# A change to a kernel

A Trainium2 kernel in raw Bass. Each change is traced through the code before it is run; then its result is given, and at the end why.

## The inputs

From the reference program:

~~~python
D_MODEL = 1024
BATCH = 1
SEQ = 1024
DEPTH = 2
N_A = DEPTH // 2
N_B = DEPTH - N_A
RET_HEADS = 4
RET_QK_DIM = D_MODEL // RET_HEADS
RET_V_DIM = 2 * D_MODEL // RET_HEADS
RET_CHUNK = 128
ROPE_BASE = 10000.0
RET_IN_WIDTH = 2 * RET_HEADS * RET_QK_DIM + 2 * RET_HEADS * RET_V_DIM
FOX_HEADS = 16
FOX_HEAD_DIM = D_MODEL // FOX_HEADS
Q_BLOCK = 128
FORGET_BIAS_CENTER = 2.0
D_FF = 4 * D_MODEL
EPS = 1e-6
MAX_POS_OFFSET = 4096
kernel_name = "yoco_retention_forgetting_attention_adaln"
_drawn_inputs = setup_inputs
def setup_inputs(seed: int = 0) -> dict:
    key = jax.random.key(seed)
    ks = jax.random.split(key, 24)
    f32 = jnp.float32
    D = D_MODEL
    def w(k, shape, fan_in, s=1.0):
        return jax.random.normal(k, shape, f32) * (s * fan_in ** -0.5)
    def gain(k, shape):
        return 1.0 + 0.02 * jax.random.normal(k, shape, f32)
    x = jax.random.normal(ks[0], (BATCH, SEQ, D), f32)
    c = jax.random.normal(ks[1], (BATCH, D), f32)
    offset = jax.random.randint(ks[2], (BATCH, 1), 0, MAX_POS_OFFSET, dtype=jnp.int32)
    positions = offset + jnp.arange(SEQ, dtype=jnp.int32)[None, :]
    return {
        "x": x,
        "c": c,
        "positions": positions,
        "norm_mix_gain": gain(ks[3], (DEPTH, D)),
        "norm_mlp_gain": gain(ks[4], (DEPTH, D)),
        "w_ada": w(ks[5], (DEPTH, D, 6 * D), D, 0.5),
        "b_ada": 0.02 * jax.random.normal(ks[6], (DEPTH, 6 * D), f32),
        "w_mlp_in": w(ks[7], (DEPTH, D, D_FF), D),
        "w_mlp_out": w(ks[8], (DEPTH, D_FF, D), D_FF),
        "ret_w_in": w(ks[9], (N_A, D, RET_IN_WIDTH), D),
        "ret_norm_gain": gain(ks[10], (N_A, RET_HEADS, RET_V_DIM)),
        "ret_w_out": w(ks[11], (N_A, RET_HEADS * RET_V_DIM, D), RET_HEADS * RET_V_DIM),
        "kv_norm_gain": gain(ks[12], (D,)),
        "kv_w_ada": w(ks[13], (D, 2 * D), D, 0.5),
        "kv_b_ada": 0.02 * jax.random.normal(ks[14], (2 * D,), f32),
        "kv_w": w(ks[15], (D, 2 * D + FOX_HEADS), D),
        "forget_bias": FORGET_BIAS_CENTER + 0.1 * jax.random.normal(ks[16], (FOX_HEADS,), f32),
        "k_norm_gain": gain(ks[17], (FOX_HEAD_DIM,)),
        "fox_w_in": w(ks[18], (N_B, D, 2 * D), D),
        "q_norm_gain": gain(ks[19], (N_B, FOX_HEAD_DIM)),
        "fox_w_out": w(ks[20], (N_B, D, D), D),
    }
def setup_inputs(seed=0):
    import zlib
    import numpy as np
    out = dict(_drawn_inputs(seed))
    spreads = {}
    factors = {'norm_mix_gain': 7.494,
     'norm_mlp_gain': 4.746,
     'ret_norm_gain': 8.0,
     'kv_norm_gain': 31.413,
     'kv_b_ada': 8.0,
     'forget_bias': 8.0,
     'k_norm_gain': 32.922,
     'q_norm_gain': 32.906}
    for name, (base, spread) in spreads.items():
        noise = np.random.default_rng([zlib.crc32(name.encode()), seed]).standard_normal(out[name].shape)
        drawn = base * np.exp(spread * noise) if base else spread * noise
        out[name] = __import__('jax').numpy.asarray(drawn.astype(out[name].dtype))
    for name, factor in factors.items():
        out[name] = (out[name] * factor).astype(out[name].dtype)
    return out
~~~

## The kernel

This version passes the check below. Parts that the changes do not touch are left out, as marked.

~~~python
from contextlib import ExitStack
import numpy as np
import concourse.bass as bass
from concourse import mybir
ALU = mybir.AluOpType
ACT = mybir.ActivationFunctionType
AX = mybir.AxisListType
F32 = mybir.dt.float32
F32R = mybir.dt.float32r
BF16 = mybir.dt.bfloat16
I32 = mybir.dt.int32
P = 128
D = 1024
S = 1024
KT = D // P
HALF = 512
D_FF = 4 * D
RET_HEADS = 4
RET_DK = D // RET_HEADS
RET_DV = 2 * D // RET_HEADS
VT = RET_DV // P
FOX_HEADS = 16
# ... lines 23 to 30 left out
W_FOX = 80
W_MLP1 = 84
A_QK, A_V, A_G, A_MLP0 = 8, 24, 40, 56
A_FK, A_FV, A_FF, A_FQ, A_OG, A_MLP1, A_OUT = 88, 96, 104, 105, 113, 121, 153
D_RET, D_MLP0, D_FOX, D_MLP1, D_END = 0, 32, 96, 112, 176
Z_RET, Z_MLP0, Z_FOX, Z_MLP1 = 0, 32, 64, 80
ZR_MLP1 = 64
E_QK, E_V, E_G, E_FK, E_FV, E_FQ, E_OG = 16, 80, 80, 144, 176, 176, 208
T_V, T_FK, T_FV, T_FQ = 16, 144, 144, 208
ADA0, ADA1, ADAKV = 0, 48, 96
class Tally:
    def __init__(self, sem):
        self.sem, self.n, self.run = sem, 0, 0
    def add(self, ins):
        ins.then_inc(self.sem, 1)
        self.n += 1
        return self.now()
    def now(self):
        return self.run + self.n
    def loop(self, i, per):
        self.start, self.per = self.n, per
        self.run = i * per
    def end(self, trips):
        assert self.n - self.start == self.per, (self.n - self.start, self.per)
        self.n = self.start + self.per * trips
        self.run = 0
def build(nc, x, vec_a, vec_b, forget_bias, positions, w_ada, kv_w_ada, w_mlp_in, w_mlp_out, ret_w_in,
          ret_w_out, kv_w, fox_w_in, fox_w_out, ret_decay, out):
    with ExitStack() as ctx:
        def sem(name):
            return ctx.enter_context(nc.semaphore(name))
# ... lines 62 to 72 left out
        (h_hi, h_lo), (rq, rk, rv, rg, rdec, rs), (fq, fk, fv, fog, pt1, probs_short), (out_stage,) = region(
            64 * 1024,
            [("h_hi", [P, KT, S], F32R), ("h_lo", [P, KT, S], F32R)],
            [("rq", [P, 2, S], F32), ("rk", [P, 2, S], F32), ("rv", [P, 8, RET_DV], F32),
             ("rg", [P, VT, S], F32), ("rdec", [P, S], F32), ("rs", [P, 2, HALF], F32)],
            [("fq", [P, 2, 2, S], F32), ("fk", [P, 2, 2, S], F32), ("fv", [P, 2, 8, P], F32),
             ("fog", [P, S], F32), ("pt1", [P, 8, HALF], F32), ("probs_short", [P, 2, HALF], F32)],
            [("out_stage", [P, 8, S], F32)])
        (z_hi, z_lo), (stage, cosT, sinT), (_, wf_hi, wf_lo) = region(
            32 * 1024,
            [("z_hi", [P, 4, S], F32R), ("z_lo", [P, 4, S], F32R)],
            [("stage", [P, 6, S], F32), ("cosT", [P, S], F32), ("sinT", [P, S], F32)],
            [("under_stage", [P, 6, S], F32), ("wf_hi", [P, KT, P], F32R), ("wf_lo", [P, KT, P], F32R)])
        w_raw = sb("w_raw", [P, 2, 2048])
        w_hi = sb("w_hi", [P, 2, 2048], F32R)
        w_lo = sb("w_lo", [P, 2, 2048], F32R)
        misc = sb("misc", [P, 5, S])
# ... lines 90 to 93 left out
        one_col = sb("one_col", [P, 1])
# ... lines 95 to 113 left out
        y_ret = misc[:, 0:2, :].rearrange("p a (b n) -> p (a b) n", n=HALF)
        y_sq = misc[:, 2, :].rearrange("p (b n) -> p b n", n=HALF)
# ... lines 116 to 121 left out
        MIX0_G, MLP_G, KV_G, RET_G, C_AT, KG, QG, FREQ = 0, 16, 32, 40, 56, 64, 65, 66
        ps = ctx.enter_context(nc.psum_tensor("ps", [P, 4, 2, HALF], F32))
        pair = [ps[:, b, :, :].rearrange("p a n -> p (a n)") for b in range(4)]
        bank = [ps[:, b // 2, b % 2, :] for b in range(8)]
        ada_ps = bank[6]
# ... lines 127 to 129 left out
        qk_s = scratch("qk_s", (16, P, S))
        g_s = scratch("g_s", (16, P, S))
        v_s = scratch("v_s", (S, 2 * D))
        fk_s = scratch("fk_s", (8, P, S))
        fq_s = scratch("fq_s", (8, P, S))
        og_s = scratch("og_s", (8, P, S))
        fv_s = scratch("fv_s", (S, D))
        fc_s = scratch("fc_s", (2, FOX_HEADS, 2, S))
        const_step, const_ready = sem("const_step"), sem("const_ready")
        small_loaded, pos_loaded, wf_loaded = sem("small_loaded"), sem("pos_loaded"), sem("wf_loaded")
        stage_dma = [sem(f"stage_dma{i}") for i in range(8)]
        w_loaded = [sem(f"w_loaded{i}") for i in range(2)]
        ada_loaded = [sem(f"ada_loaded{i}") for i in range(2)]
        hi_done, lo_done = sem("hi_done"), sem("lo_done")
        w_begun = sem("w_begun")
        a_full, a_free = sem("a_full"), sem("a_free")
        d_full, d_free = sem("d_full"), sem("d_free")
        sq_ready, sq_used, stat_full = sem("sq_ready"), sem("sq_used"), sem("stat_full")
# ... lines 148 to 154 stand in the diff
        rot_done = sem("rot_done")
        t_full, t_copied = sem("t_full"), sem("t_copied")
        hsq_ready, hsum_full = sem("hsq_ready"), sem("hsum_full")
# ... lines 158 to 170 stand in the diff
        logit_full, max_done, exp_done, inv_done, norm_done = (
            [sem(f"{length}_{what}") for length in ("short", "long")]
            for what in ("logit_full", "max_done", "exp_done", "inv_done", "norm_done"))
        pt_full, pt_copied = sem("pt_full"), sem("pt_copied")
        pv_full, pv_read = sem("pv_full"), sem("pv_read")
        out_done = sem("out_done")
        blocks = [(hf, b, max(P * b, HALF * hf), HALF * (hf + 1) - max(P * b, HALF * hf))
# ... lines 178 to 182 left out
        def logit_ps(n):
            return bank[6] if n % 2 == 0 else pair[n // 2 % 2]
        def pt_ps(n):
            return bank[5] if n % 2 == 0 else pair[2]
# ... lines 187 to 190 left out
        def in_part(t, slot, u, k):
            return t[:, slot, k * 256 + u * P:k * 256 + (u + 1) * P]
        def out_part(t, slot, m, k):
            return t[:, slot, k * 512 + m * P:k * 512 + (m + 1) * P]
# ... lines 195 to 202 left out
        def _(sp):
# ... lines 204 to 206 left out
            def load_pair(p, slot, src, first=False):
                if not first:
                    sp.wait_ge(lo_done, p - 1)
                dst = w_raw[:, slot, :].rearrange("p (k m) -> p k m", k=src.shape[1])
                sp.dma_start(dst, src).then_inc(w_loaded[slot], 16)
            def in_pair(w, col):
                return in_w(w)[:, :, bass.ds(col, 256)]
            def out_pair(w, row, j):
                rows = w[bass.ds(row, 512), :].rearrange("(k p) n -> p k n", p=P)
# ... lines 216 to 251 left out
            sp.dma_start(wf_raw[:], in_w(kv_w)[:, :, 2 * D:2 * D + FOX_HEADS]).then_inc(wf_loaded, 16)
# ... lines 253 to 265 left out
        def _(pool):
# ... lines 267 to 275 left out
            for t in range(8):
                pool.dma_start(xin[t], x[t * P:(t + 1) * P, :]).then_inc(stage_dma[t], 16)
# ... lines 278 to 282 left out
            def spill(slot, dst, waited, value):
                wait_run(waited, value)
                pool.dma_start(dst, stage[:, slot, :]).then_inc(stage_dma[slot], 16)
            def v_tiles(dst, unit):
                return dst.rearrange("(b p) n -> p b n", p=P)[:, :, bass.ds(unit * P, P)]
            def spill_v(slot, dst, value):
                wait_run(t_copied, value)
                pool.dma_start(dst, stage[:, slot, :].rearrange("p (b n) -> p b n", n=P))\
                    .then_inc(stage_dma[slot], 16)
            def sum_squares(a):
                for k in range(1, 6):
# ... lines 294 to 297 left out
                    nc.gpsimd.tensor_tensor(rstd[:], before, squared(a)[:, k % 2, :], ALU.add).then_inc(sq_used, 1)
            sum_squares(0)
            with pool.Fori(0, 4) as i:
                for j in range(4):
                    spill(j, qk_s[bass.ds(i * 4 + j, 1)].rearrange("a p n -> p (a n)"),
                          rot_done, i * 2 + (j // 2 + 1))
            with pool.Fori(0, 4) as i:
                for j in range(4):
                    spill_v(T_SLOT + j % 2, v_tiles(v_s, i * 4 + j), i * 4 + (j + 1))
            for j in range(4):
                pool.wait_ge(stage_dma[j], E_G)
            for j in range(2):
                pool.wait_ge(stage_dma[T_SLOT + j], T_FK)
            with pool.Fori(0, 4) as i:
                for j in range(4):
                    spill(j, g_s[bass.ds(i * 4 + j, 1)].rearrange("a p n -> p (a n)"),
# ... lines 314 to 327 stand in the diff
            load_head(0)
            for j in range(4):
                pool.wait_ge(stage_dma[j], E_FK)
            load_gate(0)
            with pool.Fori(1, RET_HEADS) as h:
                wait_run(att_done, h)
# ... lines 334 to 338 left out
            with pool.Fori(0, 2) as i:
                for j in range(4):
                    spill(j, fk_s[bass.ds(i * 4 + j, 1)].rearrange("a p n -> p (a n)"),
# ... lines 342 to 345 left out
            pool.wait_ge(f_cum, 2)
            for side, rows in enumerate(((0, 2), (2, 1))):
                for n, row in enumerate(rows):
                    pool.dma_start(fc_s[side, :, n, :], misc[0:FOX_HEADS, row, :]).then_inc(f_saved, 16)
            with pool.Fori(0, 2) as i:
                for j in range(4):
                    spill(j, fq_s[bass.ds(i * 4 + j, 1)].rearrange("a p n -> p (a n)"),
                          hn_done, i * 4 + (8 + j + 3))
            for j in range(4):
                pool.wait_ge(stage_dma[j], E_OG)
            with pool.Fori(0, 2) as i:
                for j in range(4):
                    spill(j, og_s[bass.ds(i * 4 + j, 1)].rearrange("a p n -> p (a n)"),
                          a_free, i * 4 + (A_OG + j + 1))
            for j in range(2):
                pool.wait_ge(stage_dma[T_SLOT + j], T_FQ)
# ... lines 362 to 377 stand in the diff
            load_fox(0, 0)
            load_fox(1, 1)
            for j in range(4):
                pool.wait_ge(stage_dma[j], E_OG + 32)
            load_og(0)
            with pool.Fori(0, 3) as i:
                for par in range(2):
                    wait_run(pv_read, i * 8 + (par * 4 + 6))
                    load_og(i + i + (par + 1))
                    wait_run(pv_full, i * 8 + (par * 4 + 4))
                    load_fox(i * 2 + (par + 2), par)
            pool.wait_ge(pv_read, 30)
            load_og(7)
# ... lines 391 to 397 stand in the diff
                    act.wait_ge(w_begun, p)
                nc.scalar.activation(w_hi[:, slot, :], w_raw[:, slot, :], ACT.Copy).then_inc(hi_done, 1)
            def squares(a, ready):
                for k in range(KT):
# ... lines 402 to 404 left out
                    nc.scalar.activation(squared(a)[:, k % 2, :], xT[:, k, :], ACT.Square)\
                      .then_inc(sq_ready, 1)
            def root(a):
                act.wait_ge(stat_full, a + 1)
# ... lines 409 to 415 stand in the diff
                    if k >= 2:
                        act.wait_ge(h_lo_done, 8 * b + k - 1)
                    nc.scalar.activation(stage[:, 2 + k % 2, :], stage[:, k % 2, :], ACT.Identity,
# ... lines 419 to 424 stand in the diff
                act.wait_ge(stage_dma[j], slot_free)
                nc.scalar.activation(stage[:, j, :], a_pair(job, j), func).then_inc(a_free, 1)
            def a_pair(job, j):
                base = job if isinstance(job, int) else job_parity
# ... lines 429 to 431 left out
            for f in range(KT):
                act.wait_ge(a_full, f + 1)
                nc.scalar.activation(xT[:, f, :], pair[f % 2], ACT.Copy).then_inc(a_free, 1)
            squares(0, lambda k: (a_free, k + 1))
            prep(0, 0, first=True)
            act.wait_ge(angle_ready, 2)
            nc.scalar.activation(sinT[:], sinT[:], ACT.Sin).then_inc(trig_done, 1)
            nc.scalar.activation(cosT[:], cosT[:], ACT.Sin, scale=-1.0, bias=float(np.pi / 2)).then_inc(trig_done, 1)
            root(0)
            h_high(0, ADA0)
            def in_phase(trips, w_base, a_base, slot_base, per_body, func=ACT.Copy, first=False):
                nonlocal job_parity
                job_parity = a_base
                with act.Fori(0, trips) as i:
                    for j in range(4):
                        if j % 2 == 0:
                            prep(i * 2 + (w_base + j // 2 + 1), (j // 2 + 1) % 2,
                                 first=False)
# ... lines 450 to 452 left out
            in_phase(4, W_V, A_V, E_V, 0)
            in_phase(4, W_G, A_G, E_G, 16, ACT.Silu)
            with act.Fori(0, RET_HEADS) as h:
                def y_out(hf):
# ... lines 457 to 469 stand in the diff
                    act.wait_ge(yvar_ready, h * 2 + (hf + 1))
                    nc.scalar.activation(rstd_ret, rstd_ret, ACT.Exp, scale=-0.5).then_inc(yrstd_done, 1)
                    for v in range(VT):
                        act.wait_ge(z_ready, h * 8 + (4 * hf + v + 1))
                        nc.scalar.activation(z_hi[:, v, hf * HALF:(hf + 1) * HALF], z_ret[:, v % 2, :], ACT.Copy)\
# ... lines 475 to 479 left out
            def mlp(trips, w_base, a_base, ready_base, last=False):
                def slice_(s, fin=False):
                    for j in range(4):
                        if j % 2 == 0:
                            prep(s * 4 + (w_base + j // 2 + 1), (j // 2 + 1) % 2)
                        act.wait_ge(a_full, s * 4 + (a_base + j + 1))
# ... lines 486 to 489 left out
                        nc.scalar.activation(z_hi[:, j, :], relu_out[:, j % 2, :], ACT.Square)\
                          .then_inc(z_hi_done, 1)
                    prep(s * 4 + (w_base + 3), 1)
# ... lines 493 to 502 left out
            def head_norm_phase(trips, w_base, a_base, slot_base, u_base):
                def evac_head(i, j):
                    act.wait_ge(a_full, i * 4 + (a_base + j + 1))
                    act.wait_ge(stage_dma[j], i * 16 + slot_base)
                    nc.scalar.activation(stage[:, j, :], pair[(a_base + j) % 2], ACT.Copy).then_inc(a_free, 1)
# ... lines 508 to 512 left out
                def head_root(i, j):
# ... lines 514 to 517 left out
                    nc.scalar.activation(t, t, ACT.Exp, scale=-0.5).then_inc(hrstd_done, 1)
                with act.Fori(0, trips) as i:
                    prep(i * 2 + (w_base + 1), 1)
# ... lines 521 to 523 left out
                    prep(i * 2 + (w_base + 2), 0)
# ... lines 525 to 532 left out
            squares(2, lambda k: (d_free, D_FOX - 8 + k + 2))
            root(2)
            h_high(2, ADAKV)
            head_norm_phase(2, W_FK, A_FK, E_FK, 0)
            in_phase(2, W_FV, A_FV, E_FV, 0)
            act.wait_ge(wf_zero, 2)
            act.wait_ge(wf_loaded, 16)
            nc.scalar.activation(wf_hi[:, :, 0:FOX_HEADS], wf_raw[:], ACT.Copy).then_inc(wf_hi_done, 1)
# ... lines 541 to 554 stand in the diff
            in_phase(2, W_OG, A_OG, E_OG, 16, ACT.Sigmoid)
            def pt_copy(pr16, n):
                blk = fox_steps[n][1]
                dst = (pt0, pt1)[blk // 4][:, 0:blk + 1, (blk % 4) * P:(blk % 4 + 1) * P]
                act.wait_ge(pt_full, pr16 + (n + 1))
                nc.scalar.activation(dst, pt_ps(n).rearrange("p (b n) -> p b n", n=P)[:, 0:blk + 1, :], ACT.Copy)\
                  .then_inc(pt_copied, 1)
            with act.Fori(0, 2) as g:
                with act.Fori(0, 2) as pp:
                    for par in range(2):
                        pr16 = g * 64 + pp * 32 + par * 16
                        def exps(n):
                            w = P * (fox_steps[n][1] + 1)
                            act.wait_ge(max_done[n % 2], g * 32 + pp * 16 + (par * 8 + n // 2 + 1))
                            nc.scalar.activation(probs(n)[:, 0:w], logit_ps(n)[:, 0:w], ACT.Exp,
# ... lines 570 to 580 left out
                        for hf in range(2):
                            act.wait_ge(pv_read, g * 16 + pp * 8 + (4 * par + hf + 5))
                            nc.scalar.activation(
                                z_hi[:, bass.ds(pp * 2 + par, 1), hf * HALF:(hf + 1) * HALF]
                                .rearrange("p a n -> p (a n)"),
                                y_fox[:, hf * HALF:(hf + 1) * HALF], ACT.Copy).then_inc(z_hi_done, 1)
# ... lines 587 to 592 left out
            for t in range(8):
                act.wait_ge(a_full, A_OUT + t + 1)
                nc.scalar.activation(out_stage[:, t, :], pair[(A_OUT + t) % 2], ACT.Copy).then_inc(a_free, 1)
        @block.vector
        def _(dve):
            step = Tally(dve_step)
            TT, TS, STT = nc.vector.tensor_tensor, nc.vector.tensor_scalar, nc.vector.scalar_tensor_tensor
            def chain(ins):
                step.add(ins)
                dve.wait_ge(dve_step, step.now())
            def prep(p, slot):
                dve.wait_ge(hi_done, p + 1)
                TT(w_lo[:, slot, :], w_raw[:, slot, :], w_hi[:, slot, :].bitcast(F32), ALU.subtract)\
                    .then_inc(lo_done, 1)
# ... lines 607 to 615 left out
            def ada_columns(chunk):
                dve.wait_ge(ada_ps_done, chunk + 1)
                cols = bass.ds(chunk * 8, 8)
                TT(ada[:, cols], ada_ps[:, 0:8], bias_a[:, cols], ALU.add).then_inc(ada_read, 1)
            def modulation(b, scale_at, gain_at):
                STT(out=mod[:, b, :], in0=ada[:, scale_at:scale_at + KT], scalar=1.0,
                    in1=vec[:, gain_at:gain_at + KT], op0=ALU.add, op1=ALU.mult).then_inc(mod_done, 1)
# ... lines 623 to 633 left out
            nc.vector.memset(one_col[:], 1.0).then_inc(d_free, 1)
# ... lines 635 to 641 left out
            nc.vector.tensor_copy(bias_a[:], bank[7][:, 0:112]).then_inc(vec_sb, 1)
            nc.vector.tensor_copy(vec[:], bank[7][:, 128:195]).then_inc(vec_sb, 1)
# ... lines 644 to 656 left out
            dve.wait_ge(a_full, 8)
# ... lines 658 to 679 left out
            def rotary(unit, j):
# ... lines 681 to 688 left out
                TT(x2, x2, t1, ALU.add).then_inc(rot_done, 1)
# ... lines 690 to 699 left out
            def v_copy(n, j, slot_free):
                dve.wait_ge(t_full, n + (j + 1))
                dve.wait_ge(stage_dma[T_SLOT + j % 2], slot_free)
# ... lines 703 to 719 left out
            def add_job(job, m, gate, src=None):
                dve.wait_ge(d_full, job + (m + 1))
                STT(out=xT[:, m, :], in0=pair[2 + m % 2] if src is None else src, scalar=ada[:, gate + m:gate + m + 1],
                    in1=xT[:, m, :], op0=ALU.mult, op1=ALU.add).then_inc(d_free, 1)
            dve.wait_ge(ada_read, 14)
            with dve.Fori(0, RET_HEADS) as h:
# ... lines 726 to 732 left out
                def z(hf, v):
                    cols = slice(hf * HALF, (hf + 1) * HALF)
                    if v == 0:
                        dve.wait_ge(ret_g_loaded, h * 16 + 16)
                    dve.wait_ge(y_copied, h * 8 + (4 * hf + v + 1))
                    if hf or v >= 2:
                        dve.wait_ge(z_lo_done, h * 8 + (4 * hf + v - 1))
                    STT(out=z_ret[:, v % 2, :], in0=y_ret[:, v, :], scalar=gain_now[:, v:v + 1],
                        in1=rg[:, v, cols], op0=ALU.mult, op1=ALU.mult).then_inc(y_used, 1)
# ... lines 742 to 744 left out
                def z_low(hf, v):
                    cols = slice(hf * HALF, (hf + 1) * HALF)
                    n = h * 8 + (4 * hf + v + 1)
                    dve.wait_ge(z_hi_done, n)
                    TT(z_lo[:, v, cols], z_ret[:, v % 2, :], z_hi[:, v, cols].bitcast(F32), ALU.subtract)\
                        .then_inc(z_lo_done, 1)
                def add_squares(hf, v):
                    dve.wait_ge(y_squared, h * 8 + (4 * hf + v + 1))
# ... lines 753 to 755 left out
                    TT(y_acc, before, y_sq[:, v % 2, :], ALU.add).then_inc(ysq_added, 1)
# ... lines 757 to 780 left out
            def mlp(trips, w_base, a_base, d_base, z_base, ready_base, gate, last=False):
                def slice_(s, fin=False):
                    def low(j):
                        dve.wait_ge(z_hi_done, s * 4 + (z_base + j + 1))
                        dve.wait_ge(z_ready, s * 4 + (ready_base + j + 1))
                        TT(z_lo[:, j, :], sq_out[:, j % 2, :], z_hi[:, j, :].bitcast(F32), ALU.subtract)\
                            .then_inc(z_lo_done, 1)
                    for j in range(4):
# ... lines 789 to 791 left out
                        dve.wait_ge(z_lo_done, s * 4 + (z_base + j - 1))
# ... lines 793 to 805 left out
            def norm(a, b, scale_at, gain_at):
                modulation(b, scale_at, gain_at)
                if a is not None:
                    dve.wait_ge(rstd_done, a + 1)
                normed(b)
            norm(1, 1, ADA0 + 32, MLP_G)
            mlp(8, W_MLP0, A_MLP0, D_MLP0, Z_MLP0, Z_MLP0, ADA0 + 40)
            def head_norms(trips, w_base, a_base, u_base, gain_at):
# ... lines 814 to 817 left out
                with dve.Fori(0, trips) as i:
                    prep(i * 2 + (w_base + 1), 1)
                    prep(i * 2 + (w_base + 2), 0)
                    for j in range(4):
                        apply(i * 4 + u_base, j)
            norm(2, 2, ADAKV + 8, KV_G)
# ... lines 824 to 831 left out
                v_copy(i * 4 + 16, 3, i * 32 + (T_FV + 16))
            H16 = FOX_HEADS
            for t in (wf_hi, wf_lo):
                nc.vector.memset(t[:].bitcast(F32), 0.0).then_inc(wf_zero, 1)
# ... lines 836 to 842 stand in the diff
            dve.wait_ge(f_ln, 1)
            chain(STT(out=f_soft, in0=f_val, scalar=0.0, in1=f_soft, op0=ALU.min, op1=ALU.subtract))
# ... lines 845 to 853 stand in the diff
            head_norms(2, W_FQ, A_FQ, 8, QG)
            with dve.Fori(0, 2) as i:
                for j in (0, 2):
                    prep(i * 2 + (W_OG + j // 2 + 1), (j // 2 + 1) % 2)
            with dve.Fori(0, 2) as g:
                with dve.Fori(0, 2) as pp:
                    for par in range(2):
                        pr4 = g * 16 + pp * 8 + par * 4
                        pr = g * 4 + pp * 2 + par
                        def row_max(n):
                            dve.wait_ge(logit_full[n % 2], pr * 8 + (n // 2 + 1))
# ... lines 865 to 867 left out
                        def scale_probs(n):
                            dve.wait_ge(exp_done[n % 2], pr * 8 + (n // 2 + 1))
# ... lines 870 to 872 left out
                            dve.wait_ge(inv_done[n % 2], pr * 8 + (n // 2 + 1))
                            TS(probs(n)[:, 0:w], probs(n)[:, 0:w], inv, None, ALU.mult).then_inc(norm_done[n % 2], 1)
                        def y_gate(n):
                            hd, grp, src = fox_values[n]
                            mine, cols = slice(64 * hd, 64 * hd + 64), slice(grp * HALF, (grp + 1) * HALF)
# ... lines 878 to 880 left out
                        def z_half(hf):
                            dve.wait_ge(pv_read, pr4 + (5 + hf))
                            dve.wait_ge(z_hi_done, pr * 2 + (Z_FOX + hf + 1))
                            kt, cols = bass.ds(pp * 2 + par, 1), slice(hf * HALF, (hf + 1) * HALF)
                            TT(z_lo[:, kt, cols].rearrange("p a n -> p (a n)"), y_fox[:, cols],
                               z_hi[:, kt, cols].rearrange("p a n -> p (a n)").bitcast(F32), ALU.subtract)\
                                .then_inc(z_lo_done, 1)
# ... lines 888 to 891 left out
                        for short in range(2, 16, 2):
# ... lines 893 to 896 left out
                            if short == 8:
                                dve.wait_ge(og_loaded, pr * 16 + 16)
# ... lines 899 to 913 left out
        def _(pe):
            MM = nc.tensor.matmul
            def split_product(outs, hi, lo, b_hi, b_lo, k, last_k, begin, end):
                first, last = k == 0, k == last_k
                for hf in range(2):
                    cols = slice(hf * HALF, (hf + 1) * HALF)
                    m = MM(outs[hf], hi, b_hi[:, k, cols], start=first, stop=False)
                    if begin is not None and hf == 0:
                        m.then_inc(begin, 1)
                    MM(outs[hf], hi, b_lo[:, k, cols], start=False, stop=False)
                for hf in range(2):
                    cols = slice(hf * HALF, (hf + 1) * HALF)
                    m = MM(outs[hf], lo, b_hi[:, k, cols], start=False, stop=last)
                if last:
                    m.then_inc(end, 1)
            def in_unit(p, slot, u, a_job, a_par, h_ready=None):
                if u == 0:
                    pe.wait_ge(lo_done, p + 1)
                pe.wait_ge(a_free, a_job - 1)
                outs = (bank[2 * a_par], bank[2 * a_par + 1])
                for k in range(KT):
                    if h_ready is not None:
# ... lines 936 to 951 stand in the diff
                        pe.wait_ge(sq_used, 5 * a + 5)
                    else:
                        pe.wait_ge(sq_ready, 8 * a + 6 + n)
                    for hf in range(2):
                        cols = slice(hf * HALF, (hf + 1) * HALF)
                        m = MM(stat_ps[:, cols], mean_all[:], src[:, cols], start=n == 0, stop=n == 2)
                m.then_inc(stat_full, 1)
            def ada_sums(chunk, first=False):
                pe.wait_ge(ada_acc_done, chunk * 8 + 8)
                if not first:
                    pe.wait_ge(ada_read, chunk)
                for c in range(8):
                    m = MM(ada_ps[:, c:c + 1], ada_acc[:, c * P:(c + 1) * P], one_col[:, 0:1], start=c == 0, stop=c == 7,
# ... lines 965 to 968 left out
            nc.tensor.transpose(bank[7][:, 0:112], rows_a[:], ident[0:112, 0:112]).then_inc(vec_ps, 1)
            nc.tensor.transpose(bank[7][:, 128:195], rows_b[:], ident[0:67, 0:67]).then_inc(vec_ps, 1)
            for f in range(KT):
                if f >= 2:
                    pe.wait_ge(a_free, f - 1)
                for t in range(8):
                    if f == 0:
                        pe.wait_ge(stage_dma[t], 16)
                    m = nc.tensor.transpose(pair[f % 2][:, t * P:(t + 1) * P], xin[t][:, f * P:(f + 1) * P], ident[:])
                m.then_inc(a_full, 1)
# ... lines 979 to 988 left out
            def in_two_units(p, slot, a_job, a_par, h_ready):
                pe.wait_ge(lo_done, p + 1)
                for k in range(KT):
                    pe.wait_ge(h_lo_done, h_ready + k + 1)
                    for u in range(2):
                        par = (a_par + u) % 2
# ... lines 995 to 999 left out
            def in_body(i, w_base, a_base, h_ready, after=None, joint=False):
# ... lines 1001 to 1011 left out
                for j in range(4):
                    in_unit(i * 2 + (w_base + j // 2), j // 2, j % 2, i * 4 + (a_base + j), (a_base + j) % 2,
# ... lines 1014 to 1022 left out
                in_body(i, W_V, A_V, 0, lambda j: v_transposes(i * 4 + A_V, i * 4, j))
                ada_sums(i + 6)
            with pe.Fori(0, 4) as i:
                in_body(i, W_G, A_G, 0)
                ada_sums(i + 10)
# ... lines 1028 to 1037 stand in the diff
                        m = MM(bank[4 + n % 2][:, 0:w], rk[:, d, b * P:(b + 1) * P], rq[:, d, q0:q0 + w],
                               start=d == 0, stop=d == 1)
                    m.then_inc(score_full, 1)
                def value(n):
                    hf, b, q0, w = blocks[n]
                    pe.wait_ge(score_done, h * NB + (n + 1))
                    if n == 4:
                        pe.wait_ge(y_copied, h * 8 + 4)
                    last = n in (3, NB - 1)
                    for v in range(VT):
                        m = MM(bank[v][:, HALF - w:HALF], rv[:, b, v * P:(v + 1) * P], rs[:, n % 2, 0:w],
# ... lines 1049 to 1051 left out
                def y_sums(hf):
                    pe.wait_ge(ysq_added, h * 6 + (3 * hf + 3))
                    MM(bank[7], mean_all[:], y_acc, start=True, stop=True).then_inc(yvar_full, 1)
# ... lines 1055 to 1061 left out
                pe.wait_ge(lo_done, h * 2 + (W_RET + 1))
                def half_job(m, hf):
                    out_bank = ret_pair(m)[:, hf * HALF:(hf + 1) * HALF]
                    if m >= 2 and hf == 0:
                        pe.wait_ge(y_copied, h * 8 + 8)
                    cols = slice(hf * HALF, (hf + 1) * HALF)
                    for k in range(4):
                        pe.wait_ge(z_lo_done, h * 8 + (4 * hf + k + 1))
                        hi, lo = out_part(w_hi, 0, m, k), out_part(w_lo, 0, m, k)
                        mm = MM(out_bank, hi, z_hi[:, k, cols], start=k == 0, stop=False)
                        if m == 0 and hf == 0 and k == 0:
                            mm.then_inc(w_begun, 1)
                        MM(out_bank, hi, z_lo[:, k, cols], start=False, stop=False)
                        mm = MM(out_bank, lo, z_hi[:, k, cols], start=False, stop=k == 3)
                    if hf == 1:
                        mm.then_inc(d_full, 1)
                    elif m == 0:
                        mm.then_inc(att_done, 1)
# ... lines 1080 to 1085 left out
                    half_job(m, 1)
                for m in range(4, 8):
                    out_job(h * 2 + (W_RET + m // 4), m // 4, m, h * 8 + D_RET)
            def mlp(trips, w_base, a_base, d_base, z_base, h_ready):
                with pe.Fori(0, trips) as s:
# ... lines 1091 to 1098 stand in the diff
                pe.wait_ge(hsq_ready, u + (j + 1))
                if j >= 2:
                    pe.wait_ge(hvar_ready, u + (j - 1))
                for hf in range(2):
                    cols = slice(hf * HALF, (hf + 1) * HALF)
                    m = MM(pair[2 + j % 2][:, cols], mean_head[:], stage[:, T_SLOT + j % 2, cols], start=True, stop=True)
# ... lines 1105 to 1112 left out
            for k in range(KT):
                split_product((bank[2 * (A_FF % 2)], bank[2 * (A_FF % 2) + 1]), wf_hi[:, k, :], wf_lo[:, k, :],
                              h_hi, h_lo, k, KT - 1, None, a_full)
            with pe.Fori(0, 2) as i:
                in_body(i, W_FQ, A_FQ, 24, lambda j: head_sums(i * 4 + 8, j), joint=True)
# ... lines 1118 to 1120 left out
            pe.wait_ge(hvar_ready, 16)
            with pe.Fori(0, 2) as g:
                with pe.Fori(0, 2) as pp:
                    for par in range(2):
                        pr16 = g * 64 + pp * 32 + par * 16
# ... lines 1126 to 1132 stand in the diff
                            last = n - 2 if n % 2 == 0 else n - 4
                            if last >= 0:
                                pe.wait_ge(exp_done[n % 2], pr8 + (last // 2 + 1))
                            dst = logit_ps(n)
                            q = fq[0:66, par, hd, i * P:(i + 1) * P]
                            if w > HALF:
                                MM(dst[:, 0:HALF], q, fk[0:66, par, hd, 0:HALF], start=True, stop=True)
                            c0 = HALF * (i // 4)
                            MM(dst[:, c0:w], q, fk[0:66, par, hd, c0:w], start=True, stop=False)
# ... lines 1142 to 1153 left out
                        def values(n):
                            hd, grp, dst = fox_values[n]
                            if n % 2 == 0:
                                pe.wait_ge(fox_v_loaded[par], g * 32 + pp * 16 + 16)
# ... lines 1158 to 1161 left out
                            for b in range(nb):
                                c = max(0, P * (b - 4 * grp))
                                m = MM(bank[dst][:, c:HALF], fv[:, par, b, :], pt[:, b, c:HALF],
# ... lines 1165 to 1175 left out
                            if rnd < 6:
                                logits(long + 4)
                            if rnd == 3:
                                values(0)
                                values(1)
# ... lines 1181 to 1188 stand in the diff
                pe.wait_ge(a_free, A_OUT + t - 1)
                for f in range(KT):
                    if t == 0:
                        pe.wait_ge(d_free, D_END - 8 + f + 2)
                    m = nc.tensor.transpose(pair[(A_OUT + t) % 2][:, f * P:(f + 1) * P], xT[:, f, t * P:(t + 1) * P],
                                            ident[:])
                m.then_inc(a_full, 1)
def kernel(x, c, positions, norm_mix_gain, norm_mlp_gain, w_ada, b_ada, w_mlp_in, w_mlp_out, ret_w_in,
# ... lines 1197 to 1205 left out
    def rows(a):
        return np.reshape(np.asarray(a), (-1, P))
    vec_a = np.concatenate([rows(b_ada), rows(kv_b_ada)])
    k_gain, q_gain = np.asarray(k_norm_gain).reshape(1, -1), np.asarray(q_norm_gain).reshape(1, -1)
    vec_b = np.concatenate([rows(norm_mix_gain), rows(norm_mlp_gain), rows(kv_norm_gain), rows(ret_norm_gain),
                            rows(c), np.concatenate([k_gain, k_gain], 1), np.concatenate([q_gain, q_gain], 1),
# ... lines 1212 to 1228 left out
~~~

## The check

Each version is built for the chip and then run in the instruction-level simulator with its race detector on. The run must end, and the outputs must be finite and agree with the reference within bounds. A version can fail by a data race, a semaphore race, a deadlock, NaN or inf, wrong values, a read of memory that it has not written, or a refusal by the build. The simulator fills memory that was never written with NaN and refuses most reads of bytes that still belong to an earlier tile. The race detector takes semaphore waits and drains, with what follows from them, as order. Queue order serves between TensorE's matmuls and transposes, except in the row-tile case below; on another engine it does not order a compute instruction's write after an earlier compute instruction's read, whatever the distance. It also counts as data races, when nothing orders them, two engines on one PSUM bank and 32-partition quadrant, reads included; two matmuls from different row tiles of one tiling mode into one bank and quadrant; and two Pool instructions in which different Q7 cores both read or both write the same 16 partitions, the cores being counted from each operand's start partition. A wait on an engine's compute instruction covers its earlier compute instructions. Most reads of SBUF or PSUM bytes last written under another tensor's name are refused, padding included.

## Change 1, to the kernel above

~~~diff
--- before.py
+++ after.py
@@ -148,7 +148,7 @@
         var_ready, rstd_done = sem("var_ready"), sem("rstd_done")
         xn_ready, h_done, h_hi_done, h_lo_done = (
             sem("xn_ready"), sem("h_done"), sem("h_hi_done"), sem("h_lo_done"))
-        dve_step, act_step = sem("dve_step"), sem("act_step")
+        dve_step = sem("dve_step")
         vec_ps, vec_sb, c_done, mod_done = sem("vec_ps"), sem("vec_sb"), sem("c_done"), sem("mod_done")
         ada_acc_done, ada_ps_done, ada_read = sem("ada_acc_done"), sem("ada_ps_done"), sem("ada_read")
         angle_ready, trig_done = sem("angle_ready"), sem("trig_done")
@@ -158,13 +158,14 @@
         hvar_ready, hrstd_done = sem("hvar_ready"), sem("hrstd_done")
         hn_done = sem("hn_done")
         z_ready, z_hi_done, z_lo_done = sem("z_ready"), sem("z_hi_done"), sem("z_lo_done")
-        ret_loaded, ret_g_loaded, att_done = sem("ret_loaded"), sem("ret_g_loaded"), sem("att_done")
+        ret_loaded = [sem(f"ret_loaded{i}") for i in range(2)]
+        ret_g_loaded, att_done = sem("ret_g_loaded"), sem("att_done")
         score_full, score_done = sem("score_full"), sem("score_done")
         y_full, y_copied, y_squared, y_used = sem("y_full"), sem("y_copied"), sem("y_squared"), sem("y_used")
         ysq_added, yvar_full, yvar_ready, yrstd_done = (
             sem("ysq_added"), sem("yvar_full"), sem("yvar_ready"), sem("yrstd_done"))
         wf_hi_done, wf_lo_done, wf_zero = sem("wf_hi_done"), sem("wf_lo_done"), sem("wf_zero")
-        f_z, f_abs, f_ln, f_cum, f_saved = sem("f_z"), sem("f_abs"), sem("f_ln"), sem("f_cum"), sem("f_saved")
+        f_exp, f_abs, f_ln, f_cum, f_saved = sem("f_exp"), sem("f_abs"), sem("f_ln"), sem("f_cum"), sem("f_saved")
         fox_qk_loaded = [sem(f"fox_qk_loaded{i}") for i in range(2)]
         fox_v_loaded = [sem(f"fox_v_loaded{i}") for i in range(2)]
         og_loaded = sem("og_loaded")
@@ -314,14 +315,16 @@
                           a_free, i * 4 + (A_G + j + 1))
             pool.wait_ge(a_full, A_MLP0)
             def load_head(h):
-                def tiles(src, first, n):
-                    return src[bass.ds(first, n)].rearrange("a p n -> p a n")
-                pool.dma_start(rq[:], tiles(qk_s, h * 2, 2)).then_inc(ret_loaded, 16)
-                pool.dma_start(rk[:], tiles(qk_s, h * 2 + 8, 2)).then_inc(ret_loaded, 16)
-                pool.dma_start(rdec[:], ret_decay[bass.ds(h, 1)].rearrange("a p n -> p (a n)"))\
-                    .then_inc(ret_loaded, 16)
-                pool.dma_start(rv[:], v_s.rearrange("(b p) n -> p b n", p=P)[:, :, bass.ds(h * RET_DV, RET_DV)])\
-                    .then_inc(ret_loaded, 16)
+                def tokens(src, first, hf):
+                    return src[bass.ds(first, 2), :, hf * HALF:(hf + 1) * HALF].rearrange("a p n -> p a n")
+                for hf in range(2):
+                    cols = slice(hf * HALF, (hf + 1) * HALF)
+                    pool.dma_start(rq[:, :, cols], tokens(qk_s, h * 2, hf)).then_inc(ret_loaded[hf], 16)
+                    pool.dma_start(rk[:, :, cols], tokens(qk_s, h * 2 + 8, hf)).then_inc(ret_loaded[hf], 16)
+                    pool.dma_start(rdec[:, cols], ret_decay[bass.ds(h, 1), :, cols].rearrange("a p n -> p (a n)"))\
+                        .then_inc(ret_loaded[hf], 16)
+                    rows = v_s[cols, bass.ds(h * RET_DV, RET_DV)].rearrange("(b p) n -> p b n", p=P)
+                    pool.dma_start(rv[:, 4 * hf:4 * hf + 4, :], rows).then_inc(ret_loaded[hf], 16)
             def load_gate(h):
                 pool.dma_start(rg[:], g_s[bass.ds(h * VT, VT)].rearrange("a p n -> p a n"))\
                     .then_inc(ret_g_loaded, 16)
@@ -362,16 +365,15 @@
             pool.wait_ge(f_saved, 64)
             pool.wait_ge(a_full, A_MLP1)
             def load_fox(pr, par):
-                for hd in range(2):
-                    def head_rows(src):
-                        return src[bass.ds(pr, 1), 64 * hd:64 * hd + 64, :].rearrange("a p n -> p (a n)")
-                    def gate_rows(side):
-                        return fc_s[side, bass.ds(pr * 2 + hd, 1), :, :].rearrange("a r n -> (a r) n")
-                    done = fox_qk_loaded[par]
-                    pool.dma_start(fq[0:64, par, hd, :], head_rows(fq_s)).then_inc(done, 16)
-                    pool.dma_start(fk[0:64, par, hd, :], head_rows(fk_s)).then_inc(done, 16)
-                    pool.dma_start(fq[64:66, par, hd, :], gate_rows(0)).then_inc(done, 16)
-                    pool.dma_start(fk[64:66, par, hd, :], gate_rows(1)).then_inc(done, 16)
+                def head_rows(src):
+                    return src[bass.ds(pr, 1)].rearrange("a (h p) n -> p (a h) n", p=64)
+                def gate_rows(side):
+                    return fc_s[side, bass.ds(pr * 2, 2), :, :].rearrange("h r n -> r h n")
+                done = fox_qk_loaded[par]
+                pool.dma_start(fq[0:64, par, :, :], head_rows(fq_s)).then_inc(done, 16)
+                pool.dma_start(fk[0:64, par, :, :], head_rows(fk_s)).then_inc(done, 16)
+                pool.dma_start(fq[64:66, par, :, :], gate_rows(0)).then_inc(done, 16)
+                pool.dma_start(fk[64:66, par, :, :], gate_rows(1)).then_inc(done, 16)
                 pool.dma_start(fv[:, par, :, :], v_tiles(fv_s, pr)).then_inc(fox_v_loaded[par], 16)
             def load_og(pr):
                 pool.dma_start(fog[:], og_s[bass.ds(pr, 1)].rearrange("a p n -> p (a n)")).then_inc(og_loaded, 16)
@@ -391,7 +393,6 @@
             sum_squares(3)
         @block.scalar
         def _(act):
-            step = Tally(act_step)
             def prep(p, slot, first=False):
                 act.wait_ge(w_loaded[slot], (p // 2) * 16 + 16 if isinstance(p, int) else p * 8 + (16 - 8 * slot))
                 if not first:
@@ -409,7 +410,7 @@
                 nc.scalar.activation(rstd[:], stat_ps, ACT.Ln, bias=EPS).then_inc(var_ready, 1)
                 act.wait_ge(var_ready, a + 1)
                 nc.scalar.activation(rstd[:], rstd[:], ACT.Exp, scale=-0.5).then_inc(rstd_done, 1)
-            def h_high(b, shift):
+            def h_high(b, shift, old_h_used=None):
                 act.wait_ge(mod_done, b + 1)
                 for k in range(KT):
                     act.wait_ge(xn_ready, 8 * b + k + 1)
@@ -419,6 +420,8 @@
                                          scale=mod[:, b, k:k + 1], bias=ada[:, shift + k:shift + k + 1])\
                       .then_inc(h_done, 1)
                     act.wait_ge(h_done, 8 * b + k + 1)
+                    if k == 0 and old_h_used:
+                        act.wait_ge(a_full, old_h_used)
                     nc.scalar.activation(h_hi[:, k, :], stage[:, 2 + k % 2, :], ACT.Copy).then_inc(h_hi_done, 1)
             def evac(job, j, slot_free, func=ACT.Copy):
                 act.wait_ge(a_full, job + (j + 1))
@@ -457,13 +460,15 @@
                     act.wait_ge(y_full, h * 2 + (hf + 1))
                     if hf == 1:
                         act.wait_ge(y_used, h * 8 + 4)
-                    for v in range(VT):
+                    def copy(v):
                         nc.scalar.activation(y_ret[:, v, :], bank[v], ACT.Copy).then_inc(y_copied, 1)
-                    for v in range(VT):
+                    def square(v):
                         if v >= 2:
                             act.wait_ge(ysq_added, h * 6 + (3 * hf + 1))
-                        act.wait_ge(y_copied, h * 8 + (4 * hf + v + 1))
-                        nc.scalar.activation(y_sq[:, v % 2, :], y_ret[:, v, :], ACT.Square).then_inc(y_squared, 1)
+                        nc.scalar.activation(y_sq[:, v % 2, :], bank[v], ACT.Square).then_inc(y_squared, 1)
+                    for what in ((copy, square), (square, copy))[hf]:
+                        for v in range(VT):
+                            what(v)
                     act.wait_ge(yvar_full, h * 2 + (hf + 1))
                     nc.scalar.activation(rstd_ret, bank[7], ACT.Ln, scale=float(D // RET_DV), bias=EPS)\
                       .then_inc(yvar_ready, 1)
@@ -541,14 +546,13 @@
             act.wait_ge(a_full, A_FF + 1)
             nc.scalar.activation(misc[0:FOX_HEADS, 0, :], pair[A_FF % 2][0:FOX_HEADS, :], ACT.Identity,
                                  bias=f_bias[:, 0:1]).then_inc(a_free, 1)
+            h_high(3, ADA1, old_h_used=A_FQ)
             act.wait_ge(f_abs, 1)
-            nc.scalar.activation(misc[0:FOX_HEADS, 1, :], misc[0:FOX_HEADS, 1, :], ACT.Exp, scale=-1.0)
-            step.add(nc.scalar.activation(misc[0:1, 4, 0:1], one_col[0:1, 0:1], ACT.Copy))
-            act.wait_ge(act_step, step.now())
+            nc.scalar.activation(misc[0:FOX_HEADS, 1, :], misc[0:FOX_HEADS, 1, :], ACT.Exp, scale=-1.0)\
+              .then_inc(f_exp, 1)
+            act.wait_ge(f_exp, 1)
             nc.scalar.activation(misc[0:FOX_HEADS, 1, :], misc[0:FOX_HEADS, 1, :], ACT.Ln, bias=1.0)\
               .then_inc(f_ln, 1)
-            act.wait_ge(a_full, A_FQ)
-            h_high(3, ADA1)
             for j in range(2):
                 act.wait_ge(stage_dma[T_SLOT + j], T_FQ)
             head_norm_phase(2, W_FQ, A_FQ, E_FQ, 8)
@@ -836,7 +840,10 @@
             dve.wait_ge(wf_hi_done, 1)
             dve.wait_ge(wf_loaded, 16)
             TT(wf_lo[:, :, 0:H16], wf_raw[:], wf_hi[:, :, 0:H16].bitcast(F32), ALU.subtract).then_inc(wf_lo_done, 1)
-            f_val, f_soft, f_one, f_sum = (misc[0:H16, n, :] for n in (0, 1, 2, 3))
+            for j in range(4):
+                dve.wait_ge(stage_dma[j], E_FV)
+            norm(None, 3, ADA1 + 8, MIX0_G + 8)
+            f_val, f_soft, f_one = (misc[0:H16, n, :] for n in (0, 1, 2))
             dve.wait_ge(a_free, A_FF + 1)
             STT(out=f_soft, in0=f_val, scalar=-1.0, in1=f_val, op0=ALU.mult, op1=ALU.max).then_inc(f_abs, 1)
             nc.vector.memset(f_one, 1.0)
@@ -845,9 +852,6 @@
             nc.vector.tensor_tensor_scan(f_val, f_one, f_soft, 0.0, ALU.mult, ALU.add).then_inc(f_cum, 1)
             dve.wait_ge(f_cum, 1)
             TS(f_soft, f_val, -1.0, None, ALU.mult).then_inc(f_cum, 1)
-            for j in range(4):
-                dve.wait_ge(stage_dma[j], E_FV)
-            norm(None, 3, ADA1 + 8, MIX0_G + 8)
             chain(TS(vec[:, QG:QG + 1], vec[:, QG:QG + 1], float(FOX_DH) ** -0.5, None, ALU.mult))
             for j in range(2):
                 dve.wait_ge(stage_dma[T_SLOT + j], T_FQ)
@@ -936,16 +940,24 @@
                         pe.wait_ge(h_lo_done, h_ready + k + 1)
                     split_product(outs, in_part(w_hi, slot, u, k), in_part(w_lo, slot, u, k), h_hi, h_lo, k,
                                   KT - 1, w_begun if (u == 0 and k == 0) else None, a_full)
-            def out_job(p, slot, m, d_job, z_count=None, z_parts=1):
+            def out_job(p, slot, m, d_job):
                 if m % 4 == 0:
                     pe.wait_ge(lo_done, p + 1)
                 pe.wait_ge(d_free, d_job + m)
                 outs = (bank[4 + 2 * (m % 2)], bank[5 + 2 * (m % 2)])
                 for k in range(4):
-                    if m == 0 and z_count is not None:
-                        pe.wait_ge(z_lo_done, z_count + (k + 1) * z_parts)
                     split_product(outs, out_part(w_hi, slot, m % 4, k), out_part(w_lo, slot, m % 4, k), z_hi, z_lo,
                                   k, 3, w_begun if (m % 4 == 0 and k == 0) else None, d_full)
+            def out_two_jobs(p, slot, d_job, z_count, z_parts=1):
+                pe.wait_ge(lo_done, p + 1)
+                for k in range(4):
+                    pe.wait_ge(z_lo_done, z_count + (k + 1) * z_parts)
+                    for m in range(2):
+                        if k == 0:
+                            pe.wait_ge(d_free, d_job + m)
+                        split_product((bank[4 + 2 * m], bank[5 + 2 * m]), out_part(w_hi, slot, m, k),
+                                      out_part(w_lo, slot, m, k), z_hi, z_lo, k, 3,
+                                      w_begun if m == 0 and k == 0 else None, d_full)
             def norm_sums(a):
                 for n, src in enumerate((rstd[:], squared(a)[:, 0, :], squared(a)[:, 1, :])):
                     if n == 0:
@@ -1028,10 +1040,12 @@
             pe.wait_ge(a_free, A_MLP0)
             pe.wait_ge(ada_read, 14)
             with pe.Fori(0, RET_HEADS) as h:
-                pe.wait_ge(ret_loaded, h * 64 + 64)
+                pe.wait_ge(ret_loaded[0], h * 64 + 64)
                 pe.wait_ge(d_free, h * 8 + 1)
                 def score(n):
                     hf, b, q0, w = blocks[n]
+                    if n == 4:
+                        pe.wait_ge(ret_loaded[1], h * 64 + 64)
                     if n >= 2:
                         pe.wait_ge(score_done, h * NB + (n - 1))
                     for d in range(2):
@@ -1091,8 +1105,9 @@
                     in_two_units(s * 4 + w_base, 0, s * 4 + a_base, a_base % 2, h_ready)
                     for j in (2, 3):
                         in_unit(s * 4 + (w_base + 1), 1, j % 2, s * 4 + (a_base + j), (a_base + j) % 2)
-                    for m in range(8):
-                        out_job(s * 4 + (w_base + 2 + m // 4), m // 4, m, s * 8 + d_base, s * 4 + z_base)
+                    out_two_jobs(s * 4 + (w_base + 2), 0, s * 8 + d_base, s * 4 + z_base)
+                    for m in range(2, 8):
+                        out_job(s * 4 + (w_base + 2 + m // 4), m // 4, m, s * 8 + d_base)
             norm_sums(1)
             mlp(8, W_MLP0, A_MLP0, D_MLP0, Z_MLP0, 8)
             def head_sums(u, j):
@@ -1126,7 +1141,7 @@
                         pr8 = g * 32 + pp * 16 + par * 8
                         pr4 = g * 16 + pp * 8 + par * 4
                         pe.wait_ge(d_free, g * 8 + (D_FOX + 1))
-                        pe.wait_ge(fox_qk_loaded[par], g * 256 + pp * 128 + 128)
+                        pe.wait_ge(fox_qk_loaded[par], g * 128 + pp * 64 + 64)
                         def logits(n):
                             hd, i = fox_steps[n]
                             w = P * (i + 1)
@@ -1181,8 +1196,9 @@
                         values(2)
                         values(3)
                 pe.wait_ge(pv_read, g * 16 + 18)
-                for m in range(8):
-                    out_job(g * 2 + (W_FOX + m // 4), m // 4, m, g * 8 + D_FOX, g * 8 + Z_FOX, 2)
+                out_two_jobs(g * 2 + W_FOX, 0, g * 8 + D_FOX, g * 8 + Z_FOX, 2)
+                for m in range(2, 8):
+                    out_job(g * 2 + (W_FOX + m // 4), m // 4, m, g * 8 + D_FOX)
             norm_sums(3)
             mlp(8, W_MLP1, A_MLP1, D_MLP1, Z_MLP1, 32)
             for t in range(8):
~~~

### Trace

1. Hunks in order.
 - `act_step` is dropped. `ret_loaded` becomes two semaphores. `f_z` gives way to `f_exp`.
 - `load_head` splits rq, rk, rdec and rv into token halves.
 - `load_fox` merges both heads into four DMAs.
 - The scalar `step` is removed, and `h_high` gains `old_h_used`.
 - The retention squares now read `bank[v]`, with an order that depends on hf.
 - `h_high(3)` moves before the Exp, which now increments `f_exp`.
 - DVE moves `norm(None, 3, ...)` before the forget-gate work.
 - PE gains `out_two_jobs` on banks 4 to 7. It also gets new `ret_loaded` waits and a new `fox_qk_loaded` count.

2. `load_head`. For hf 0, rq and rk get columns 0:512 of two units, rdec gets columns 0:512, and rv gets blocks 0 to 3 from v_s rows 0:512. For hf 1 the other halves are filled. That is four DMAs of 16 per semaphore, 64 per head, and the waits ask `h * 64 + 64`: 64 at h=0, 192 at h=2, 256 at h=3. Blocks 0 to 3 have q below 512 and b at most 3, so they stay in the first half. Block 4 begins hf 1, and `score(4)` waits for the second semaphore first. Could the next head's increments meet the present wait? The next `load_head` follows `att_done`, which PE raises after both waits, so they cannot. The full 16 of each of the four DMAs, 64 per head, means all data has landed (Trainium skill, DMA page).

3. `load_fox`. The source `[1,128,S]` becomes 64 partitions by 2 heads by S, matching `fq[0:64, par, :, :]`. The gate source, 2 heads by 2 rows by S, becomes 2 rows by 2 heads by S, matching `fq[64:66, par, :, :]`. Partitions sit in dim 0 on the SBUF side. Each load adds 64. Each parity is loaded four times, and the waits are 64, 128, 192 and 256 from `g * 128 + pp * 64 + 64`. The counts agree.

4. Forget gate on ACT and DVE. The Exp waits `f_abs`, and the Ln waits `f_exp` at 1, which orders the in-place read after write. `one_col` is still used by `ada_sums`. Could the moved norm deadlock? DVE runs norm 3 before `f_abs`, and ACT runs `h_high(3)` before waiting on `f_abs`. Both take the same order, and norm needs only ACT's h work. The bias Identity into misc row 0 precedes `h_high` and needs only `a_full` 105.

5. Is the old h still being read when h_hi is rewritten? `old_h_used=A_FQ` is 105, and `A_FF + 1` is also 105, the end of the FF product, which is the last user before FQ. The wait sits before the first h_hi write. The stage slots are covered by DVE's E_FV waits before `xn_ready`. The V units' transposes are covered by DVE's earlier `v_copy` calls. This closes.

6. `out_two_jobs`. m=0 writes banks 4 and 5, m=1 writes 6 and 7. Their waits are `d_free >= d_job` and `d_job + 1`. With one initial increment, the second means every add up to job d_job-1 is done, so banks 6 and 7 are free. For MLP0 slice 0 that is 32 and 33, which DVE can reach without the new jobs. At k=3 `d_full` rises for m=0 and then m=1, the order `add_job` expects. `w_begun` is raised once. `z_lo_done` is waited per k before either job reads z.

7. The same function in Fox starts on banks 6 and 7 after only the first z part, where formerly all four had passed. Are reads of those banks outstanding? `pe.wait_ge(pv_read, g * 16 + 18)` stands first: with 2 initial increments and 16 per group, it covers the value reads of all four pairs. The logits in bank 6 were consumed before the values they feed. No open access is found.

8. Retention squares. The new reads are `nc.scalar.activation(y_sq[:, v % 2, :], bank[v], ACT.Square)`. The sequence comes from `((copy, square), (square, copy))[hf]`, so hf 0 issues four copies and then four squares, and hf 1 issues four squares and then four copies.
 For hf 1 at h=0, PE's jobs with m >= 2 wait `y_copied` at 8. The copies are last, so a wait on them covers the earlier squares and the banks are free.

9. For hf 0 at h=0, the four copies bring `y_copied` to 4, and the squares of banks 0 to 3 come after. PE's `value(4)` is the first block of hf 1 (hf 0 has blocks 0 to 3). It holds only
 `pe.wait_ge(score_done, h * NB + (n + 1))` and `if n == 4: pe.wait_ge(y_copied, h * 8 + 4)`.
 It then writes `bank[v][:, HALF - w:HALF]` for v = 0 to 3. For b=0 in hf 1, w is 512, the whole bank. Before the change the squares read `y_ret` in SBUF, so count 4 released the banks properly. Now count 4 says nothing about the squares.

10. Does another wait order those squares before `value(4)`? Squares 2 and 3 of hf 0 wait `ysq_added` at 1, so they start only after DVE has added the first two. That delays them past the release. The candidate is `y_sums(0)`, which waits `ysq_added` at 3 and so implies all four squares. Its call lies in left-out lines. Had it preceded `value(4)`, the printed `y_copied` wait would already have been redundant in the old code, because the old squares waited on the copies. The printed wait therefore points to `y_sums(0)` being issued later. DVE's `score_done` concerns block 4's scores, and no printed line ties it to squares. The same gap recurs at 12 for h=1 and 28 for h=3.

11. Consequence: PE writes banks 0 to 3 while ScalarE reads them over all four quadrants. The Trainium skill's PSUM page has two engines on one bank and quadrant as a collision, so both the missing order and the bank conflict count. A square could also take hf 1 partial sums, but the detector meets the access pair first.

12. Within hf 1 the y_sq slots are safe: `yvar_full` of hf 0 follows the last add, and slots 0 and 1 are rewritten only after `ysq_added` reaches 4.

13. Weighing: loads, counts, gate order and paired output jobs close. The exposed access is the hf 0 square of `bank[v]` after `y_copied` has released the bank. The forecast is a data race in the first retention head, with the unseen place of `y_sums(0)` as the remaining doubt.

Verdict before the run: it fails with a data race (chance of passing: 22 in 100).

### Result

The version failed with a data race.

~~~text
PsumBankConflict: PSUM bank conflict (core 0): PE WRITE(ps) and the earlier Activation READ(ps) both use PSUM bank 0, partitions 0-31, and nothing orders them: the earlier instruction is Activation instruction #115 and engine PE is only synchronized with Activation instructions through #114.
Prior Instruction I-1458 : ACT Activation out=[dt.float32@misc_set+2048:[[5120, 128], [1, 512]]] in=[dt.float32@ps_set:[[4096, 128], [1, 512]], 0, 1, 0] func=ActivationFunctionType.Square  update:S[y_squared]++1
Current Instruction I-5108 :  PE Matmult wait:S[y_copied]>=R[PE_tmp_5105] out=[dt.float32@ps_set:[[4096, 128], [1, 512]]] in=[dt.float32@rs_set:[[1024, 128], [1, 512]], dt.float32@rv_set:[[4096, 128], [1, 128]]] start_tensor_calc=True stop_tensor_calc=False tile_size=(128, 128) tile_position=(0, 0) 
~~~

## Trying a fix

Step 9 found this. Activation instruction #115 is a `Square` reading `bank[0]` with output in `y_sq`; PE's Matmult waits only `y_copied`, which reaches #114, the fourth copy. Only hf 0 has copies first, so only its squares must take `y_ret` again, each behind its own copy; hf 1 keeps `bank[v]`.

~~~diff
--- before.py
+++ after.py
@@ -466,5 +466,8 @@
                         if v >= 2:
                             act.wait_ge(ysq_added, h * 6 + (3 * hf + 1))
-                        nc.scalar.activation(y_sq[:, v % 2, :], bank[v], ACT.Square).then_inc(y_squared, 1)
+                        if hf == 0:
+                            act.wait_ge(y_copied, h * 8 + (v + 1))
+                        nc.scalar.activation(y_sq[:, v % 2, :], bank[v] if hf else y_ret[:, v, :], ACT.Square)\
+                          .then_inc(y_squared, 1)
                     for what in ((copy, square), (square, copy))[hf]:
                         for v in range(VT):
~~~

After four hf 0 copies ScalarE no longer reads banks 0 to 3, so `y_copied` at `h * 8 + 4` releases them. The hf 1 copies wait `y_used` at `h * 8 + 4`, which likely follows the squares through `ysq_added` and the variance. In hf 1 the copies come last, so `h * 8 + 8` covers the squares. PE gains no wait and no count changes. A second fault hidden in the later loads or paired jobs is the remaining risk. Chance of passing: 86 in 100.

The patched version passed the check.

The run confirms that the race is gone and that the remaining changes pass the check together. No run tested a hunk alone, and nothing ran on a chip. The patch cures the fault, because the hf 0 squares no longer touch the bank. It gives up half of the change to the squares: hf 0 reads `y_ret` behind its own copy again. The "must" of the try is too strong: with the hf 0 squares issued before the copies, as in hf 1, the wait for `y_copied` at `h * 8 + 4` would cover their bank reads too (not run). The forecast's "likely" about `y_used` rests on left-out lines.

## Why change 1 failed

The deciding rule is the check's: a PE write and an Activation read on one bank and quadrant need an order. The old squares read `y_ret` in SBUF, so `h * 8 + 4` copies released the banks correctly.

A chip would be exposed too: the Trainium skill's PSUM page says that a TensorE write and a ScalarE read overlapping on one bank and quadrant raise `PSUM_COLLISION`, and that colliding reads mostly get wrong data. A square delayed past the write could also take the next block's sums (not run).

The trace in hindsight. The forecast of the trace was right, and step 9 decided it. Step 10 rested on left-out lines: it guessed from the printed `y_copied` wait that `y_sums(0)` comes after `value(4)`. The message settles that doubt, since at this matmul no wait had tied PE to the square. Step 2's claim that `att_done` comes after both load waits also leans on unprinted call order. The accesses closed in steps 2 to 7 stand unchanged in the patched version, which supports them under the check.

To carry over. When an engine's read is moved from an SBUF copy back to the PSUM bank, check that some wait that orders PE's rewrite of that bank counts an increment on the new last reader, on a later compute instruction or drain of its engine, or on an instruction whose engine had waited for one of these, separately for each issue order the code uses.
